# A change to a kernel

A Trainium2 kernel in Tile for eight cores. Each change is traced through the code before it is run; then its result is given, and at the end why.

## The inputs

From the reference program:

~~~python
D_MODEL = 1024
BATCH = 1
SEQ = 512
DEPTH = 1
CHUNK = 64
EPS = 1e-6
LRU_WIDTH = D_MODEL
LRU_BLOCKS = 16
LRU_BLOCK = LRU_WIDTH // LRU_BLOCKS
CONV_WIDTH = 4
LRU_C = 8.0
N_Q_HEADS = 16
N_KV_HEADS = 4
HEAD_DIM = 64
Q_GROUP = N_Q_HEADS // N_KV_HEADS
ATTN_WIDTH = N_Q_HEADS * HEAD_DIM
KV_WIDTH = N_KV_HEADS * HEAD_DIM
WINDOW = 128
WINDOW_CHUNKS = WINDOW // CHUNK
ROPE_THETA = 500000.0
ROPE_DIM = HEAD_DIM // 4
PEER_HEADS = 8
N_KEYS = 128
N_EXPERTS = N_KEYS * N_KEYS
PEER_QDIM = 256
PEER_HALF = PEER_QDIM // 2
PEER_TOPK = 16
PEER_TOKEN_BLOCK = 128
IN_SPLITS = [LRU_WIDTH, LRU_WIDTH, ATTN_WIDTH, KV_WIDTH, KV_WIDTH, D_MODEL, D_MODEL]
IN_COLS = sum(IN_SPLITS)
IN_OFFSETS = [int(o) for o in np.cumsum(IN_SPLITS)[:-1]]
kernel_name = "hybrid_rglru_swa_peer_block"
_drawn_inputs = setup_float32
def setup_float32(seed: int = 0) -> dict:
    key = jax.random.key(0)
    ks = jax.random.split(key, 24)
    f32 = jnp.float32
    L = DEPTH
    def nrm(k, shape, scale):
        return jax.random.normal(k, shape, f32) * scale
    a0 = jax.random.uniform(ks[10], (L, LRU_WIDTH), f32, 0.9, 0.999)
    return {
        "x": nrm(ks[0], (BATCH, SEQ, D_MODEL), 1.0),
        "norm_mix_g": 1.0 + nrm(ks[1], (L, D_MODEL), 0.02),
        "w_in": nrm(ks[2], (L, D_MODEL, IN_COLS), D_MODEL ** -0.5),
        "b_in": nrm(ks[3], (L, IN_COLS), 0.02),
        "conv_w": nrm(ks[4], (L, CONV_WIDTH, LRU_WIDTH), CONV_WIDTH ** -0.5),
        "conv_b": nrm(ks[5], (L, LRU_WIDTH), 0.02),
        "w_rg": nrm(ks[6], (L, LRU_BLOCKS, LRU_BLOCK, LRU_BLOCK), LRU_BLOCK ** -0.5),
        "b_rg": nrm(ks[7], (L, LRU_BLOCKS, LRU_BLOCK), 0.02),
        "w_ig": nrm(ks[8], (L, LRU_BLOCKS, LRU_BLOCK, LRU_BLOCK), LRU_BLOCK ** -0.5),
        "b_ig": nrm(ks[9], (L, LRU_BLOCKS, LRU_BLOCK), 0.02),
        "lru_L": jnp.log(a0) - jnp.log1p(-a0),
        "q_norm_g": 1.0 + nrm(ks[11], (L, HEAD_DIM), 0.02),
        "k_norm_g": 1.0 + nrm(ks[12], (L, HEAD_DIM), 0.02),
        "attn_sinks": nrm(ks[13], (L, N_Q_HEADS), 0.5),
        "w_o_lru": nrm(ks[14], (L, LRU_WIDTH, D_MODEL), LRU_WIDTH ** -0.5),
        "w_o_attn": nrm(ks[15], (L, ATTN_WIDTH, D_MODEL), ATTN_WIDTH ** -0.5),
        "w_out": nrm(ks[16], (L, D_MODEL, D_MODEL), D_MODEL ** -0.5),
        "norm_ffn_g": 1.0 + nrm(ks[17], (L, D_MODEL), 0.02),
        "peer_w_q": nrm(ks[18], (L, D_MODEL, PEER_HEADS * PEER_QDIM), D_MODEL ** -0.5),
        "peer_b_q": nrm(ks[19], (L, PEER_HEADS * PEER_QDIM), 0.02),
        "peer_sub_keys": nrm(ks[20], (L, PEER_HEADS, 2, N_KEYS, PEER_HALF), PEER_HALF ** -0.5),
        "peer_u": nrm(ks[21], (L, N_EXPERTS, D_MODEL), D_MODEL ** -0.5),
        "peer_v": nrm(ks[22], (L, N_EXPERTS, D_MODEL), 0.5),
    }
def setup_float32(seed=0):
    import zlib
    import numpy as np
    out = dict(_drawn_inputs(seed))
    spreads = {}
    factors = {'b_rg': 19.624, 'b_ig': 16.038, 'q_norm_g': 5.186, 'k_norm_g': 5.924, 'attn_sinks': 8.0}
    for name, (base, spread) in spreads.items():
        noise = np.random.default_rng([zlib.crc32(name.encode()), seed]).standard_normal(out[name].shape)
        drawn = base * np.exp(spread * noise) if base else spread * noise
        out[name] = __import__('jax').numpy.asarray(drawn.astype(out[name].dtype))
    for name, factor in factors.items():
        out[name] = (out[name] * factor).astype(out[name].dtype)
    return out
def setup_inputs():
    return {k: jnp.asarray(v).astype(jnp.bfloat16) for k, v in setup_float32(0).items()}
~~~

## The kernel

This version passes the check below. Lines that stand in the diff are not repeated here, as marked.

~~~python
import numpy as np
import ml_dtypes
from contextlib import ExitStack
import concourse.bass as bass
import concourse.tile as tile
from concourse import mybir
BF = mybir.dt.bfloat16
F32 = mybir.dt.float32
I32 = mybir.dt.int32
U16 = mybir.dt.uint16
ALU = mybir.AluOpType
AF = mybir.ActivationFunctionType
AX = mybir.AxisListType.X
ET = mybir.EngineType
EPS = 1e-6
ALL8 = ("core_a", "core_b", "hbm")
GROUPS = [list(range(8))]
SYNC = mybir.DependencyInfo(mybir.DependencyClass.Sync, mybir.DependencyReason.DATA)
def input_shard_spec():
    return {
        "conv_w": (None, None, ALL8),
        "conv_b": (None, ALL8),
        "w_rg": (None, ALL8, None, None),
        "b_rg": (None, ALL8, None),
        "w_ig": (None, ALL8, None, None),
        "b_ig": (None, ALL8, None),
        "lru_L": (None, ALL8),
        "attn_sinks": (None, ALL8),
        "peer_w_q": (None, None, ALL8),
        "peer_b_q": (None, ALL8),
        "peer_sub_keys": (None, ALL8, None, None, None),
        "peer_u": (None, ALL8, None),
        "peer_v": (None, ALL8, None),
    }
def _constants():
    pos = np.arange(512, dtype=np.float32)
    inv = np.float32(500000.0) ** (-np.arange(0, 16, 2, dtype=np.float32) / np.float32(16))
    ang = pos[:, None] * inv[None, :].astype(np.float32)
    cos, sin = np.cos(ang).T.astype(np.float32), np.sin(ang).T.astype(np.float32)
    cs = np.zeros((16, 2, 512), np.float32)
    cs[0:8, 0], cs[8:16, 0] = cos, cos
    cs[0:8, 1], cs[8:16, 1] = -sin, sin
    pt = np.zeros((128, 128), np.float32)
    blk = np.zeros((128, 128), np.float32)
    for h in (0, 64):
        blk[h:h + 64, h:h + 64] = 1.0
# ... lines 47 to 63 stand in the diff
    def exchange(dst, src, **kw):
        red = "reduce" in kw
        with tc.collective(replica_groups=GROUPS, shared_outs=[dst], shared_ins=[src] if red else [], sems=1) as cc:
            (r,) = cc.sems
            inc = cc.remote_dma_broadcast_einops(dst, src, remote_sem=r, **kw)
            cc.wait_inc(r, inc, acquire=[dst], acquire_for_writing=[src] if red else [])
    with ExitStack() as es:
        P0 = es.enter_context(tc.sbuf_pool(name="p0", bufs=1))
        PS = es.enter_context(tc.psum_pool(name="psum", bufs=8))
# ... lines 73 to 79 stand in the diff
        keysF = P0.tile([128, 2, 128], F32, name="keysF")
        wq = P0.tile([128, 8, 256], BF, name="wq")
# ... lines 82 to 88 stand in the diff
        v.memset(epsc[:, 0:1], EPS)
        v.memset(epsc[:, 1:2], 1e-30)
        v.memset(epsc[:, 2:3], 1.0)
        eps_b, tiny_b, one_b = epsc[:, 0:1], epsc[:, 1:2], epsc[:, 2:3]
        FR = ExitStack()
        PF = FR.enter_context(tc.sbuf_pool(name="front", bufs=1))
        PW = FR.enter_context(tc.sbuf_pool(name="wmix", bufs=1))
# ... lines 96 to 104 stand in the diff
        wrg = PF.tile([128, 2, 128], BF, name="wrg")
        sinkb = PF.tile([128, 1], BF, name="sinkb")
        sink = PF.tile([128, 1], F32, name="sink")
        wol = PW.tile([128, 8, 1024], BF, name="wol")
        woa = PW.tile([128, 8, 1024], BF, name="woa")
        wout = PW.tile([128, 8, 1024], BF, name="wout")
# ... lines 111 to 162 stand in the diff
        gp.dma_start(out=rows[6:7, :], in_=ins["b_ig"].rearrange("o b e -> o (b e)"))
        gp.dma_start(out=rows[7:8, :], in_=ins["lru_L"][:, :])
        for j in range(2):
            gp.dma_start(out=rows[8:9, j * 64:(j + 1) * 64], in_=ins["q_norm_g"][:, :])
# ... lines 167 to 172 stand in the diff
        for h in range(2):
            gp.dma_start(out=sinkb[h * 64:(h + 1) * 64, :], in_=ins["attn_sinks"][:, h:h + 1].to_broadcast([64, 1]))
        gm = PF.tile([128, 8], F32, name="gm")
        hb = PF.tile([128, 12], F32, name="hb")
        gs = PF.tile([128, 2], F32, name="gs")
        Ct = PF.tile([128, 2, 512], F32, name="Ct")
        Pq = PF.tile([128, 2, 128], F32, name="Pq")
        lnr = PF.tile([128, 512], F32, name="lnr")
        rbc = PF.tile([128, 512], F32, name="rbc")
        rmsr = PF.tile([1, 512], BF, name="rmsr")
        qk = PF.tile([128, 2, 512], F32, name="qk")
        qks = PF.tile([128, 2, 512], BF, name="qks")
        rsq = PF.tile([128, 2, 512], F32, name="rsq")
        qn = PF.tile([128, 512], F32, name="qn")
        kn = PF.tile([128, 576], F32, name="kn")
        vT = PF.tile([64, 576], BF, name="vT")
        P = PF.tile([128, 8, 128], BF, name="P")
        PT = PF.tile([128, 8, 128], BF, name="PT")
        vw = PF.tile([128, 8, 64], BF, name="vw")
        mx = PF.tile([128, 8], F32, name="mx")
        nmx = PF.tile([128, 8], F32, name="nmx")
        den = PF.tile([128, 8], F32, name="den")
        esk = PF.tile([128, 8], F32, name="esk")
        rec = PF.tile([128, 8], F32, name="rec")
        lx = PF.tile([128, 515], F32, name="lx")
        xc = PF.tile([128, 512], F32, name="xc")
        xcb = PF.tile([128, 512], BF, name="xcb")
        thr_ = PF.tile([128, 512], F32, name="th_r")
        thi = PF.tile([128, 512], F32, name="th_i")
# ... lines 202 to 207 stand in the diff
        ysL = P0.tile([128, 8, 3, 64], BF, name="ysL")
        yrL = P0.tile([128, 8, 3, 64], BF, name="yrL")
# ... lines 210 to 248 stand in the diff
        cw, cbias, gffn, bq = vec[:, 0:4], vec[:, 4:5], vec[:, 10:18], vec[:, 18:20]
        v.tensor_scalar(hb[:, 0:2], vec[:, 5:7], 0.5, None, ALU.mult)
        sc.activation(hb[:, 2:3], vec[:, 7:8], AF.Abs)
        sc.activation(hb[:, 2:3], hb[:, 2:3], AF.Exp, scale=-1.0)
        sc.activation(hb[:, 2:3], hb[:, 2:3], AF.Ln, bias=one_b)
        v.tensor_scalar(hb[:, 3:4], vec[:, 7:8], 0.0, None, ALU.min)
        v.tensor_tensor(hb[:, 4:5], hb[:, 3:4], hb[:, 2:3], ALU.subtract)
        v.tensor_scalar(hb[:, 5:6], hb[:, 4:5], 4.0, None, ALU.mult)
        v.tensor_scalar(hb[:, 6:7], hb[:, 4:5], -4.0, None, ALU.mult)
        hb_rg, hb_ig, ls4, nls4 = hb[:, 0:1], hb[:, 1:2], hb[:, 5:6], hb[:, 6:7]
        v.memset(hb[:, 8:9], float(0.5 * np.log(0.5)))
        lnh = hb[:, 8:9]
        v.tensor_copy(sink[:], sinkb[:])
        v.tensor_scalar(gs[:, 0:1], vec[:, 8:9], 0.125, None, ALU.mult)
        v.tensor_copy(gs[:, 1:2], vec[:, 9:10])
        for j in range(2):
            gp.tensor_scalar(Pq[:, j, :], pmat, gs[:, j:j + 1], None, ALU.mult)
# ... lines 266 to 298 stand in the diff
            v.tensor_tensor(t2[:], p_r[j][:], St, ALU.mult)
# ... lines 300 to 323 stand in the diff
            for h in range(2):
                hp = slice(h * 64, (h + 1) * 64)
                pe.matmul(S[n // 4][hp, (n % 4) * 128:(n % 4 + 1) * 128], qn[hp, n * 64:(n + 1) * 64], kn[hp, n * 64:n * 64 + 128], start=True, stop=True)
        v.memset(S[0][:, 0:64], -1e30)
        p_vt = ps(BF, 1024)
        for n in range(8):
            pe.transpose(p_vt[:, n * 64:(n + 1) * 64], vT[:, n * 64:n * 64 + 128], ident[0:64, 0:64])
        for hf in range(2):
# ... lines 332 to 337 stand in the diff
            sc.activation(esk[:, cs], nmx[:, cs], AF.Exp, bias=sink[:, 0:1])
            v.tensor_tensor(den[:, cs], den[:, cs], esk[:, cs], ALU.add)
            v.reciprocal(rec[:, cs], den[:, cs])
            v.tensor_tensor(P[:, cs, :], P[:, cs, :], rec[:, cs].unsqueeze(2).to_broadcast([128, 4, 128]), ALU.mult)
# ... lines 342 to 355 stand in the diff
            for m in range(4):
                pe.transpose(p_t[:, m * 128:(m + 1) * 128], P[:, hf * 4 + m, :], ident)
            v.tensor_copy(PT[:, hf * 4:hf * 4 + 4, :].rearrange("p a b -> p (a b)"), p_t[:, 0:512])
        for n in range(8):
            for h in range(2):
# ... lines 361 to 367 stand in the diff
        exchange(yrA[:], ysA[:], rearrange="R p S f -> S p R f")
        f3 = lambda t: t[:].rearrange("p (a b) -> p a b", a=8)
        m1 = P0.tile([128, 8, 64], F32, name="m1")
        m2 = P0.tile([128, 8, 64], F32, name="m2")
        mg = P0.tile([128, 8, 64], BF, name="mg")
        hsq = P0.tile([128, 8, 64], BF, name="hsq")
        rh = P0.tile([128, 64], F32, name="rh")
# ... lines 375 to 390 stand in the diff
        p_hs = ps()
        for k in range(8):
            pe.matmul(p_hs[:, 0:64], ones, hsq[:, k, :], start=(k == 0), stop=(k == 7))
        sc.activation(rh[:], p_hs[:, 0:64], AF.Ln, scale=1.0 / 1024, bias=eps_b)
        sc.activation(rh[:], rh[:], AF.Exp, scale=-0.5)
# ... lines 396 to 420 stand in the diff
            p_qq = ps()
            for k in range(8):
# ... lines 423 to 428 stand in the diff
        for bk in range(2):
            p_sc = ps()
            for b in range(4):
                tt, j = bk * 2 + b // 2, b % 2
                pe.matmul(p_sc[:, b * 128:(b + 1) * 128], q2[:, j, tt * 128:(tt + 1) * 128], keysF[:, j, :], start=True, stop=True)
            v.scalar_tensor_tensor(enc[:, bk * 4:(bk + 1) * 4, :].bitcast(I32), p_sc[:].rearrange("p (a b) -> p a b", a=4).bitcast(I32), -128,
                                   iota_lo[:].unsqueeze(1).to_broadcast([128, 4, 128]), ALU.bitwise_and, ALU.bitwise_or)
            for b in range(bk * 4, bk * 4 + 4):
# ... lines 437 to 449 stand in the diff
        idxf = PB.tile([128, 8, 16], F32, name="idxf")
        code1 = PB.tile([128, 4, 16], F32, name="code1")
        v.tensor_scalar(idxi[:], top[:].bitcast(I32), 127, None, ALU.bitwise_and)
        v.tensor_copy(idxf[:], idxi[:])
        s4 = top[:].rearrange("p (h a) k -> p h a k", a=2)
        i4 = idxf[:].rearrange("p (h a) k -> p h a k", a=2)
        v.tensor_scalar(code1[:], i4[:, :, 0, :], 128.0, 8192.0, ALU.mult, ALU.add)
        cand = PB.tile([128, 4, NC], F32, name="cand")
        ctmp = PB.tile([128, 4, NC], F32, name="ctmp")
        codes = PB.tile([128, 4, NC], F32, name="codes")
        off = 0
        for a0, na, nb in SEGS:
            w = na * nb
            for dst, A_, B_ in ((cand, s4[:, :, 0, :], s4[:, :, 1, :]), (codes, code1[:], i4[:, :, 1, :])):
                if nb == 1:
                    v.tensor_tensor(dst[:, :, off:off + w], A_[:, :, a0:a0 + na], B_[:, :, 0:1].to_broadcast([128, 4, na]), ALU.add)
                elif na == 1:
                    v.tensor_tensor(dst[:, :, off:off + w], A_[:, :, a0:a0 + 1].to_broadcast([128, 4, nb]), B_[:, :, 0:nb], ALU.add)
                else:
                    v.tensor_tensor(dst[:, :, off:off + w].rearrange("p h (a b) -> p h a b", a=na),
                                    A_[:, :, a0:a0 + na].unsqueeze(3).to_broadcast([128, 4, na, nb]),
                                    B_[:, :, 0:nb].unsqueeze(2).to_broadcast([128, 4, na, nb]), ALU.add)
            off += w
        best = PB.tile([128, 4, 16], F32, name="best")
        for h in range(4):
            v.max(best[:, h, 0:8], cand[:, h, :])
            v.match_replace(ctmp[:, h, :], best[:, h, 0:8], cand[:, h, :], -3e38)
            v.max(best[:, h, 8:16], ctmp[:, h, :])
        ex = PB.tile([128, 4, NC], F32, name="ex")
        sel = PB.tile([128, 4, NC], F32, name="sel")
        zz = PB.tile([128, 4], F32, name="zz")
        word = PB.tile([128, 4, NC], I32, name="word")
        wb = word[:].bitcast(BF).rearrange("p h (c two) -> p h c two", two=2)
        wu = word[:].bitcast(U16).rearrange("p h (c two) -> p h c two", two=2)
# ... lines 484 to 490 stand in the diff
        v.reciprocal(zz[:], zz[:])
        v.tensor_tensor(wb[:, :, :, 0], ex[:], bc(zz[:].unsqueeze(2)), ALU.mult)
        w16 = PB.tile([128, 4, 16], F32, name="w16")
        wf = word[:].bitcast(F32)
        for h in range(4):
            v.max(w16[:, h, 0:8], wf[:, h, :])
            v.match_replace(ctmp[:, h, :], w16[:, h, 0:8], wf[:, h, :], -1.0)
            v.max(w16[:, h, 8:16], ctmp[:, h, :])
        w16b = w16[:].rearrange("p h k -> p (h k)").bitcast(BF).rearrange("p (c two) -> p c two", two=2)
        w16u = w16[:].rearrange("p h k -> p (h k)").bitcast(U16).rearrange("p (c two) -> p c two", two=2)
        eid = PB.tile([128, 3, 64], U16, name="eid")
        slot = PB.tile([128, 3, 64], BF, name="slot")
        v.tensor_scalar(eid[:, 0, :], w16u[:, :, 1], 8192.0, None, ALU.subtract)
        v.tensor_scalar(eid[:, 1, :], eid[:, 0, :], 7, None, ALU.logical_shift_right)
        v.tensor_scalar(eid[:, 2, :], eid[:, 0, :], 127, None, ALU.bitwise_and)
        v.tensor_copy(slot[:, 0, :], w16b[:, :, 0])
        v.tensor_copy(slot[:, 1:3, :], eid[:, 1:3, :])
        sS = PB.tile([16, 8, 3, 64], BF, name="sS")
        sT = PB.tile([128, 3, 64], BF, name="sT")
        for c in range(3):
            p_sl = ps(BF, 1024)
            for tt in range(4):
# ... lines 513 to 520 stand in the diff
            OI = PP.tile([128, 128, 16], BF, tag="OI", name="OI")
            bt = lambda r: sT[:, r, tk].unsqueeze(1).to_broadcast([128, 128, 16])
# ... lines 523 to 561 stand in the diff
~~~

## The check

Each version is built for the chip and then run in the instruction-level simulator with its race detector on. The run must end, and the outputs must be finite and agree with the reference within bounds. A version can fail by a data race, a semaphore race, a deadlock, NaN or inf, wrong values, a read of memory that it has not written, or a refusal by the build. The simulator fills memory that was never written with NaN and refuses most reads of bytes that still belong to an earlier tile. Tile gives a tile its slot at its first write; tiles of one tag take their slots in the order in which the code first writes them, while other ready work may be reordered; a deadlock over slots is found when the kernel is built.

## Change 1, to the kernel above

~~~diff
--- before.py
+++ after.py
@@ -47,17 +47,21 @@
         for m in range(8):
             pt[h + m + 8, h + m] = 1.0
             pt[h + m, h + m + 8] = 1.0
-    own = (np.arange(128)[:, None] // 16 == np.arange(8)[None, :]).astype(np.float32)
-    f = np.concatenate([pt, np.eye(128, dtype=np.float32), own], axis=1)
+    f = np.concatenate([pt, np.eye(128, dtype=np.float32)], axis=1)
+    sel = np.zeros((8, 64, 4, 128), ml_dtypes.bfloat16)
+    for r in range(8):
+        for t in range(64):
+            sel[r, t, t // 16, r * 16 + t % 16] = 1.0
     b = np.concatenate([np.eye(128), blk, np.ones((128, 128))], axis=1).astype(ml_dtypes.bfloat16)
-    return cs, np.ascontiguousarray(f), np.ascontiguousarray(b)
+    return cs, np.ascontiguousarray(f), np.ascontiguousarray(b), sel.reshape(8 * 64, 512)
 def kernel(tc, ins, outs):
     nc = tc.nc
     v, sc, gp, pe, sy = nc.vector, nc.scalar, nc.gpsimd, nc.tensor, nc.sync
     out = outs[0]
-    cs_np, cf_np, cb_np = _constants()
+    cs_np, cf_np, cb_np, sel_np = _constants()
     cs_d = nc.inline_tensor(cs_np, name="cs_tab")
     cf_d = nc.inline_tensor(cf_np, name="cf_tab")
+    sel_d = nc.inline_tensor(sel_np, name="sel_tab")
     cb_d = nc.inline_tensor(cb_np, name="cb_tab")
     def after(a, b):
         tc.add_manual_dep(a.ins, b.ins.name, SYNC, reason="order")
@@ -73,7 +77,7 @@
         def ps(dt=F32, n=512):
             return PS.tile([128, n], dt, tag="mm", name="mm")
         cb = P0.tile([128, 384], BF, name="cb")
-        cf = P0.tile([128, 264], F32, name="cf")
+        cf = P0.tile([128, 256], F32, name="cf")
         vec = P0.tile([128, 32], F32, name="vec")
         UTa = P0.tile([128, 8, 1024], BF, name="UTa")
         keysT = P0.tile([128, 2, 128], BF, name="keysT")
@@ -82,7 +86,7 @@
         iota_lo = P0.tile([128, 128], I32, name="iota_lo")
         xown = P0.tile([128, 8, 64], F32, name="xown")
         hT = P0.tile([128, 8, 64], F32, name="hT")
-        own = P0.tile([128, 1], F32, name="own")
+        selo = P0.tile([64, 4, 128], BF, name="selo")
         ident, onesblk, ones = cb[:, 0:128], cb[:, 128:256], cb[:, 256:384]
         pmat, identF = cf[:, 0:128], cf[:, 128:256]
         epsc = P0.tile([128, 4], F32, name="epsc")
@@ -96,9 +100,10 @@
         rows = PF.tile([28, 128], BF, name="rows")
         rowg = PF.tile([8, 128], BF, name="rowg")
         xT = PF.tile([128, 8, 512], BF, name="xT")
-        wA = PF.tile([128, 8, 768], BF, name="wA")
-        wH = PF.tile([128, 8, 832], BF, name="wH")
-        wL = PF.tile([128, 8, 256], BF, name="wL")
+        warm = PF.tile([128, 512], BF, name="warm")
+        wA = PF.tile([128, 8, 832], BF, name="wA")
+        xh = PF.tile([128, 8, 512], BF, name="xh")
+        xl = PF.tile([128, 8, 512], BF, name="xl")
         sqx = PF.tile([128, 8, 512], BF, name="sqx")
         tab = PF.tile([128, 2, 512], F32, name="tab")
         brow = PF.tile([1, 832], BF, name="brow")
@@ -111,52 +116,48 @@
         x = ins["x"][0]
         w_in = ins["w_in"][0].rearrange("(k p) c -> p k c", p=128)
         b_in = ins["b_in"]
+        v.memset(warm[:], 0.0)
         gp.memset(tab[:, 0, :], 1.0)
         gp.memset(tab[:, 1, :], 0.0)
         gp.memset(wrg[:], 0.0)
-        gp.iota(iota_lo[:], [[1, 128]], base=0, channel_multiplier=0)
         with tc.manual_schedule(engines={ET.SP}):
             sy.dma_start(out=rowg[:], in_=ins["norm_mix_g"][0].rearrange("(k p) -> k p", p=128))
             sy.dma_start(out=cb[:], in_=cb_d[:, :])
-            for k in range(4):
-                sy.dma_start_transpose(out=xT[:, k, :], in_=x[:, k * 128:(k + 1) * 128])
+            sy.dma_start_transpose(out=xT[:, 0:4, :], in_=x[:, 0:512])
             pid = sy.partition_id()
             kvc = sy.snap(pid // 2)
             def load_w(lo, n, col):
                 sy.dma_start(out=wA[:, :, lo:lo + n], in_=w_in[:, :, bass.ds(col, n)])
-            load_w(256, 128, pid * 128)
-            for k in range(4, 8):
-                sy.dma_start_transpose(out=xT[:, k, :], in_=x[:, k * 128:(k + 1) * 128])
+            def load_b(lo, n, col):
+                sy.dma_start(out=brow[0:1, lo:lo + n], in_=b_in[:, bass.ds(col, n)])
             load_w(0, 128, pid * 128 + 2048)
             load_w(128, 64, kvc * 64 + 3072)
-            sy.dma_start(out=brow[0:1, 320:448], in_=b_in[:, bass.ds(pid * 128, 128)])
-            sy.dma_start(out=brow[0:1, 0:128], in_=b_in[:, bass.ds(pid * 128 + 2048, 128)])
-            for j in range(2):
-                sy.dma_start(out=brow[0:1, 128 + 64 * j:192 + 64 * j], in_=b_in[:, bass.ds(kvc * 64 + 3072, 64)])
+            sy.dma_start_transpose(out=xT[:, 4:8, :], in_=x[:, 512:1024])
+            load_w(320, 128, pid * 128)
+            load_b(0, 128, pid * 128 + 2048)
+            load_b(128, 64, kvc * 64 + 3072)
+            load_b(192, 64, kvc * 64 + 3072)
+            load_b(320, 128, pid * 128)
             sy.dma_start(out=cf[:], in_=cf_d[:, :])
-            load_w(384, 128, pid * 128 + 1024)
-            sy.dma_start(out=brow[0:1, 448:576], in_=b_in[:, bass.ds(pid * 128 + 1024, 128)])
-            load_w(192, 64, kvc * 64 + 3328)
-            sy.dma_start(out=brow[0:1, 256:320], in_=b_in[:, bass.ds(kvc * 64 + 3328, 64)])
-            load_w(512, 128, pid * 128 + 3584)
-            sy.dma_start(out=brow[0:1, 576:704], in_=b_in[:, bass.ds(pid * 128 + 3584, 128)])
-            load_w(640, 128, pid * 128 + 4608)
-            sy.dma_start(out=brow[0:1, 704:832], in_=b_in[:, bass.ds(pid * 128 + 4608, 128)])
-            sy.dma_start_transpose(out=keysT[:].rearrange("p a b -> p (a b)"), in_=ins["peer_sub_keys"][0].rearrange("h a k d -> (h a k) d"))
-            for k in range(8):
-                sy.dma_start_transpose(out=UTa[:, k, :], in_=ins["peer_u"][0, 0:1024, k * 128:(k + 1) * 128])
-            chain = []
+            sy.dma_start(out=selo[:].rearrange("p c r -> p (c r)"), in_=sel_d[bass.ds(pid * 64, 64), :])
+            load_w(256, 64, kvc * 64 + 3328)
+            load_w(448, 128, pid * 128 + 1024)
+            load_w(576, 128, pid * 128 + 3584)
+            load_w(704, 128, pid * 128 + 4608)
+            load_b(256, 64, kvc * 64 + 3328)
+            load_b(448, 128, pid * 128 + 1024)
+            load_b(576, 128, pid * 128 + 3584)
+            load_b(704, 128, pid * 128 + 4608)
+            chain = [sy.dma_start_transpose(out=keysT[:].rearrange("p a b -> p (a b)"), in_=ins["peer_sub_keys"][0].rearrange("h a k d -> (h a k) d"))]
             for wt, nm in ((wol, "w_o_lru"), (woa, "w_o_attn"), (wout, "w_out")):
                 src = ins[nm][0].rearrange("(k p) c -> p k c", p=128)
                 for q in range(4):
                     d = sy.dma_start(out=wt[:, q * 2:(q + 1) * 2, :], in_=src[:, q * 2:(q + 1) * 2, :])
-                    if len(chain) >= 2:
-                        after(d, chain[-2])
+                    if len(chain) >= 3:
+                        after(d, chain[-3])
                     chain.append(d)
             d = sy.dma_start(out=wq[:], in_=ins["peer_w_q"][0].rearrange("(k p) c -> p k c", p=128))
-            after(d, chain[-2])
-        for h in (0, 64):
-            gp.dma_start(out=tab[h:h + 16, :, :], in_=cs_d[:, :, :])
+            after(d, chain[-3])
         gp.dma_start(out=rows[0:4, :], in_=ins["conv_w"][0])
         gp.dma_start(out=rows[4:5, :], in_=ins["conv_b"][:, :])
         gp.dma_start(out=rows[5:6, :], in_=ins["b_rg"].rearrange("o b e -> o (b e)"))
@@ -167,6 +168,8 @@
             gp.dma_start(out=rows[9:10, j * 64:(j + 1) * 64], in_=ins["k_norm_g"][:, :])
         gp.dma_start(out=rows[10:18, :], in_=ins["norm_ffn_g"][0].rearrange("(k p) -> k p", p=128))
         gp.dma_start(out=rows[18:20, :], in_=ins["peer_b_q"][0].rearrange("(k p) -> k p", p=128))
+        for h in (0, 64):
+            gp.dma_start(out=tab[h:h + 16, :, :], in_=cs_d[:, :, :])
         for n, wname in enumerate(("w_rg", "w_ig")):
             for b in range(2):
                 gp.dma_start(out=wrg[b * 64:(b + 1) * 64, n, b * 64:(b + 1) * 64], in_=ins[wname][0, b])
@@ -202,6 +205,8 @@
         TT = PF.tile([128, 512], F32, name="TT")
         l1 = PF.tile([128, 512], F32, name="l1")
         lg = PF.tile([128, 512], F32, name="lg")
+        lgu = PF.tile([128, 512], F32, name="lgu")
+        lgt = PF.tile([128, 512], F32, name="lgt")
         gt = [PF.tile([128, 512], F32, name=f"gt{j}") for j in range(2)]
         ysA = P0.tile([128, 8, 64], BF, name="ysA")
         yrA = P0.tile([128, 8, 64], BF, name="yrA")
@@ -210,39 +215,47 @@
         gp.memset(kn[:, 0:64], 0.0)
         gp.memset(vT[:, 0:64], 0.0)
         gp.memset(lx[:, 0:3], 0.0)
+        gp.iota(iota_lo[:], [[1, 128]], base=0, channel_multiplier=0)
         vpid = nc.vector.partition_id()
-        ORD = ExitStack()
-        ORD.enter_context(tc.manual_schedule(engines={ET.Activation, ET.PE}))
+        es.enter_context(tc.manual_schedule(engines={ET.Activation, ET.PE}))
         sc.preload_act_table_set("natural_log_exp_and_others")
+        p_w = ps()
+        for n in range(8):
+            pe.matmul(p_w[:], warm[:, 0:128], warm[:], start=True, stop=True)
         p_g = ps(BF, 1024)
         pe.transpose(p_g[:, 0:8], rowg[:], ident[0:8, 0:8])
         v.tensor_copy(gm[:], p_g[:, 0:8])
         for k in range(8):
-            v.tensor_scalar(wH[:, k, 320:448], wA[:, k, 256:384], gm[:, k:k + 1], None, ALU.mult)
-        p_ss, p_x, p_q, p_k = ps(), ps(), ps(), ps()
-        for k in range(8):
-            if k % 3 == 2:
+            gk = gm[:, k:k + 1]
+            if k in (2, 5):
                 gp.tensor_tensor(sqx[:, k, :], xT[:, k, :], xT[:, k, :], ALU.mult)
             else:
                 sc.activation(sqx[:, k, :], xT[:, k, :], AF.Square)
-            pe.matmul(p_x[:], wH[:, k, 320:448], xT[:, k, :], start=(k == 0), stop=False)
-        for k in range(8):
-            gk = gm[:, k:k + 1]
-            v.tensor_scalar(wH[:, k, 0:128], wA[:, k, 0:128], gk, None, ALU.mult)
-            wk2 = wA[:, k, 128:192].unsqueeze(1).to_broadcast([128, 2, 64])
-            h2 = wH[:, k, 128:256].rearrange("p (a b) -> p a b", a=2)
-            v.tensor_scalar(h2, wk2, gk, None, ALU.mult)
-            v.scalar_tensor_tensor(wL[:, k, 0:128], wA[:, k, 0:128], gk, wH[:, k, 0:128], ALU.mult, ALU.subtract)
-            v.scalar_tensor_tensor(wL[:, k, 128:256].rearrange("p (a b) -> p a b", a=2), wk2, gk, h2, ALU.mult, ALU.subtract)
-        for k in range(8):
-            pe.matmul(p_ss[:], ones, sqx[:, k, :], start=(k == 0), stop=(k == 7))
-        sc.activation(lnr[:], p_ss[:], AF.Ln, scale=1.0 / 1024, bias=eps_b)
-        sc.activation(rmsr[:], lnr[0:1, :], AF.Exp, scale=0.5)
-        sc.activation(rbc[:], lnr[:], AF.Exp, scale=-0.5)
-        for k in range(8):
-            pe.matmul(p_q[:], wH[:, k, 0:128], xT[:, k, :], start=(k == 0), stop=False)
-            pe.matmul(p_k[:], wH[:, k, 128:256], xT[:, k, :], start=(k == 0), stop=False)
-        pe.matmul(p_x[:], brow[0:1, 320:448], rmsr[:], start=False, stop=True)
+            if k % 2:
+                sc.activation(xh[:, k, :], xT[:, k, :], AF.Copy, scale=gk)
+            else:
+                v.tensor_scalar(xh[:, k, :], xT[:, k, :], gk, None, ALU.mult)
+            v.scalar_tensor_tensor(xl[:, k, :], xT[:, k, :], gk, xh[:, k, :], ALU.mult, ALU.subtract)
+        v.tensor_copy(wA[:, :, 192:256], wA[:, :, 128:192])
+        p_ss, p_x, p_q, p_k = ps(), ps(), ps(), ps()
+        for hf in range(2):
+            K = range(hf * 4, hf * 4 + 4)
+            for k in K:
+                pe.matmul(p_ss[:], ones, sqx[:, k, :], start=(k == 0), stop=(k == 7))
+            if hf:
+                sc.activation(lnr[:], p_ss[:], AF.Ln, scale=1.0 / 1024, bias=eps_b)
+                sc.activation(rmsr[:], lnr[0:1, :], AF.Exp, scale=0.5)
+                sc.activation(rbc[:], lnr[:], AF.Exp, scale=-0.5)
+                for k in range(8):
+                    pe.matmul(p_x[:], wA[:, k, 320:448], xh[:, k, :], start=(k == 0), stop=False)
+            for xx in (xh, xl):
+                for k in K:
+                    pe.matmul(p_q[:], wA[:, k, 0:128], xx[:, k, :], start=(k == 0 and xx is xh), stop=False)
+                    pe.matmul(p_k[:], wA[:, k, 128:256], xx[:, k, :], start=(k == 0 and xx is xh), stop=False)
+                if hf and xx is xh:
+                    pe.matmul(p_x[:], brow[0:1, 320:448], rmsr[:], start=False, stop=True)
+        pe.matmul(p_q[:], brow[0:1, 0:128], rmsr[:], start=False, stop=True)
+        pe.matmul(p_k[:], brow[0:1, 128:256], rmsr[:], start=False, stop=True)
         p_r = ps(BF, 1024)
         pe.transpose(p_r[:, 0:20], rows[0:20, :], ident[0:20, 0:20])
         v.tensor_copy(vec[:, 0:20], p_r[:, 0:20])
@@ -266,33 +279,24 @@
             gp.tensor_scalar(Ct[:, j, :], tab[:, 0, :], gs[:, j:j + 1], None, ALU.mult)
         St = tab[:, 1, :]
         v.tensor_tensor(lx[:, 3:515], p_x[:], rbc[:], ALU.mult)
+        v.tensor_tensor(qk[:, 0, :], p_q[:], rbc[:], ALU.mult)
+        v.tensor_tensor(qk[:, 1, :], p_k[:], rbc[:], ALU.mult)
         v.tensor_scalar(xc[:], lx[:, 0:512], cw[:, 0:1], cbias, ALU.mult, ALU.add)
         for k in range(1, 4):
             v.scalar_tensor_tensor(xc[:], lx[:, k:k + 512], cw[:, k:k + 1], xc[:], ALU.mult, ALU.add)
         v.tensor_copy(xcb[:], xc[:])
-        for k in range(8):
-            pe.matmul(p_q[:], wL[:, k, 0:128], xT[:, k, :], start=False, stop=False)
-            pe.matmul(p_k[:], wL[:, k, 128:256], xT[:, k, :], start=False, stop=False)
-        pe.matmul(p_q[:], brow[0:1, 0:128], rmsr[:], start=False, stop=True)
-        pe.matmul(p_k[:], brow[0:1, 128:256], rmsr[:], start=False, stop=True)
+        p_s, p_r = [ps(), ps()], [ps(), ps()]
+        for j in range(2):
+            sc.activation(qks[:, j, :], qk[:, j, :], AF.Square)
+            pe.matmul(p_s[j][:], onesblk, qks[:, j, :], start=True, stop=True)
+        for j in range(2):
+            pe.matmul(p_r[j][:], Pq[:, j, :], qk[:, j, :], start=True, stop=True)
         p_rg, p_ig = ps(), ps()
         pe.matmul(p_rg[:], wrg[:, 0, :], xcb[:], start=True, stop=True)
         pe.matmul(p_ig[:], wrg[:, 1, :], xcb[:], start=True, stop=True)
-        sc.preload_act_table_set("gelu_apprx_tanh_and_others")
-        sc.activation(thr_[:], p_rg[:], AF.Tanh, scale=0.5, bias=hb_rg)
-        sc.activation(thi[:], p_ig[:], AF.Tanh, scale=0.5, bias=hb_ig)
-        sc.activation(TT[:], thr_[:], AF.Tanh, scale=nls4, bias=nls4)
-        sc.preload_act_table_set("natural_log_exp_and_others")
-        v.tensor_tensor(qk[:, 0, :], p_q[:], rbc[:], ALU.mult)
-        v.tensor_tensor(qk[:, 1, :], p_k[:], rbc[:], ALU.mult)
-        p_s, p_r = [None, None], [None, None]
-        for j in range(2):
-            sc.activation(qks[:, j, :], qk[:, j, :], AF.Square)
-            p_s[j], p_r[j] = ps(), ps()
-            pe.matmul(p_s[j][:], onesblk, qks[:, j, :], start=True, stop=True)
-            pe.matmul(p_r[j][:], Pq[:, j, :], qk[:, j, :], start=True, stop=True)
         for j in range(2):
             sc.activation(rsq[:, j, :], p_s[j][:], AF.Ln, scale=1.0 / 64, bias=eps_b)
+        for j in range(2):
             sc.activation(rsq[:, j, :], rsq[:, j, :], AF.Exp, scale=-0.5)
             gp.tensor_tensor(qk[:, j, :], qk[:, j, :], Ct[:, j, :], ALU.mult)
             t2 = PF.tile([128, 512], F32, name=f"t2{j}")
@@ -300,24 +304,28 @@
             v.tensor_tensor(qk[:, j, :], qk[:, j, :], t2[:], ALU.add)
             dst = qn[:] if j == 0 else kn[:, 64:576]
             v.tensor_tensor(dst, qk[:, j, :], rsq[:, j, :], ALU.mult)
-        for k in range(8):
-            v.tensor_scalar(wH[:, k, 256:320], wA[:, k, 192:256], gm[:, k:k + 1], None, ALU.mult)
-            v.tensor_scalar(wH[:, k, 448:832], wA[:, k, 384:768], gm[:, k:k + 1], None, ALU.mult)
+        sc.preload_act_table_set("exp_and_others")
+        sc.activation(thr_[:], p_rg[:], AF.Tanh, scale=0.5, bias=hb_rg)
+        sc.activation(TT[:], thr_[:], AF.Tanh, scale=nls4, bias=nls4)
+        sc.activation(thi[:], p_ig[:], AF.Tanh, scale=0.5, bias=hb_ig)
+        sc.activation(thr_[:], thr_[:], AF.Exp, scale=ls4, bias=ls4)
         def proj(lo, m):
             t = ps()
             for k in range(8):
-                pe.matmul(t[0:m, :], wH[:, k, lo:lo + m], xT[:, k, :], start=(k == 0), stop=False)
+                pe.matmul(t[0:m, :], wA[:, k, lo:lo + m], xh[:, k, :], start=(k == 0), stop=False)
             pe.matmul(t[0:m, :], brow[0:1, lo:lo + m], rmsr[:], start=False, stop=True)
             return t
         p_v = proj(256, 64)
         v.tensor_tensor(vT[:, 64:576], p_v[0:64, :], rbc[0:64, :], ALU.mult)
         p_lg = proj(448, 128)
         v.tensor_tensor(lg[:], p_lg[:], rbc[:], ALU.mult)
-        sc.activation(thr_[:], thr_[:], AF.Exp, scale=ls4, bias=ls4)
+        sc.activation(lgu[:], lg[:], AF.Square)
+        gp.tensor_scalar(lgu[:], lgu[:], 0.044715, 1.0, ALU.mult, ALU.add)
+        gp.tensor_tensor(lgu[:], lgu[:], lg[:], ALU.mult)
+        sc.preload_act_table_set("natural_log_exp_and_others")
         sc.activation(l1[:], TT[:], AF.Ln, bias=one_b)
         sc.activation(TT[:], TT[:], AF.Ln, bias=tiny_b)
         v.tensor_tensor(l1[:], TT[:], l1[:], ALU.subtract)
-        sc.activation(l1[:], l1[:], AF.Exp, scale=0.5, bias=lnh)
         v.scalar_tensor_tensor(xc[:], thi[:], 1.0, xc[:], ALU.add, ALU.mult)
         S = [ps(), ps()]
         for n in range(8):
@@ -332,6 +340,11 @@
             cs = slice(hf * 4, hf * 4 + 4)
             v.tensor_reduce(mx[:, cs], S[hf][:].rearrange("p (a b) -> p a b", a=4), AX, ALU.max)
             v.tensor_scalar(nmx[:, cs], mx[:, cs], sink[:, 0:1], -1.0, ALU.max, ALU.mult)
+        sc.preload_act_table_set("exp_and_others")
+        sc.activation(l1[:], l1[:], AF.Exp, scale=0.5, bias=lnh)
+        p_gt = [proj(576 + 128 * j, 128) for j in range(2)]
+        for hf in range(2):
+            cs = slice(hf * 4, hf * 4 + 4)
             for m in range(4):
                 n = hf * 4 + m
                 sc.activation(P[:, n, :], S[hf][:, m * 128:(m + 1) * 128], AF.Exp, bias=nmx[:, n:n + 1], accum_out=den[:, n:n + 1])
@@ -342,14 +355,14 @@
         v.tensor_copy(vw[:].rearrange("p a b -> p (a b)"), p_vt[:, 0:512])
         v.tensor_tensor(xc[:], xc[:], l1[:], ALU.mult)
         v.tensor_tensor_scan(l1[:], thr_[:], xc[:], 0.0, ALU.mult, ALU.add)
-        p_gt = [proj(576 + 128 * j, 128) for j in range(2)]
         for j in range(2):
             v.tensor_tensor(gt[j][:], p_gt[j][:], rbc[:], ALU.mult)
-        sc.preload_act_table_set("gelu_apprx_tanh_and_others")
-        sc.activation(lg[:], lg[:], AF.Gelu_apprx_tanh)
-        v.tensor_tensor(ysL[:, :, 0, :], l1[:].rearrange("p (a b) -> p a b", a=8), lg[:].rearrange("p (a b) -> p a b", a=8), ALU.mult)
-        for j in range(2):
-            sc.activation(ysL[:, :, 1 + j, :], gt[j][:].rearrange("p (a b) -> p a b", a=8), AF.Tanh, scale=0.5)
+        f8 = lambda t: t[:].rearrange("p (a b) -> p a b", a=8)
+        sc.activation(lgt[:], lgu[:], AF.Tanh, scale=0.7978845608028654)
+        for j in range(2):
+            sc.activation(ysL[:, :, 1 + j, :], f8(gt[j]), AF.Tanh, scale=0.5)
+        v.scalar_tensor_tensor(lg[:], lgt[:], 1.0, lg[:], ALU.add, ALU.mult)
+        v.scalar_tensor_tensor(ysL[:, :, 0, :], f8(l1), 0.5, f8(lg), ALU.mult, ALU.mult)
         p_y = ps()
         for hf in range(2):
             p_t = ps(BF, 1024)
@@ -361,7 +374,6 @@
                 pe.matmul(p_y[h * 64:(h + 1) * 64, n * 64:(n + 1) * 64], vw[:, n, :], PT[:, n, h * 64:(h + 1) * 64], start=True, stop=True)
         v.tensor_copy(ysA[:].rearrange("p a b -> p (a b)"), p_y[:])
         v.tensor_copy(xown[:], xT[:, :, bass.ds(vpid * 64, 64)])
-        v.tensor_copy(own[:], cf[:, bass.ds(vpid + 256, 1)])
         v.tensor_copy(keysF[:], keysT[:])
         fl = lambda t: t[:].rearrange("p s a t -> p s (a t)")
         exchange(fl(yrL), fl(ysL), rearrange="R p S f -> S p R f")
@@ -375,16 +387,22 @@
         hn = P0.tile([128, 8, 64], BF, name="hn")
         def mix(w, src):
             t = ps()
+            mm0 = None
             for n in range(8):
                 for k in range(8):
-                    pe.matmul(t[:, n * 64:(n + 1) * 64], w[:, k, n * 128:(n + 1) * 128], src(k), start=(k == 0), stop=(k == 7))
-            return t
-        p_ol = mix(wol, lambda k: yrL[:, k, 0, :])
+                    mm = pe.matmul(t[:, n * 64:(n + 1) * 64], w[:, k, n * 128:(n + 1) * 128], src(k), start=(k == 0), stop=(k == 7))
+                    mm0 = mm0 or mm
+            return t, mm0
+        p_ol, _ = mix(wol, lambda k: yrL[:, k, 0, :])
         v.scalar_tensor_tensor(m1[:], yrL[:, :, 1, :], 1.0, f3(p_ol), ALU.add, ALU.mult)
-        p_oa = mix(woa, lambda k: yrA[:, k, :])
+        p_oa, mma = mix(woa, lambda k: yrA[:, k, :])
+        usrc = ins["peer_u"][0]
+        for q in range(2):
+            d = sy.dma_start_transpose(out=UTa[:, q * 4:(q + 1) * 4, :], in_=usrc[0:1024, q * 512:(q + 1) * 512])
+            after(d, mma)
         v.scalar_tensor_tensor(m2[:], yrL[:, :, 2, :], 1.0, f3(p_oa), ALU.add, ALU.mult)
         v.tensor_tensor(mg[:], m1[:], m2[:], ALU.add)
-        p_h = mix(wout, lambda k: mg[:, k, :])
+        p_h, _ = mix(wout, lambda k: mg[:, k, :])
         v.scalar_tensor_tensor(hT[:], f3(p_h), 0.5, xown[:], ALU.mult, ALU.add)
         sc.preload_act_table_set("natural_log_exp_and_others")
         sc.activation(hsq[:], hT[:], AF.Square)
@@ -396,25 +414,28 @@
         v.tensor_tensor(m1[:], hT[:], gffn.unsqueeze(2).to_broadcast([128, 8, 64]), ALU.mult)
         v.tensor_tensor(hn[:], m1[:], rh[:].unsqueeze(1).to_broadcast([128, 8, 64]), ALU.mult)
         sc.preload_act_table_set("gelu_apprx_tanh_and_others")
-        ORD.close()
         FR.close()
         PB = es.enter_context(tc.sbuf_pool(name="back", bufs=1, reuse_waits="tile"))
+        PP = es.enter_context(tc.sbuf_pool(name="piece", bufs=2, reuse_waits="tile"))
         hnr = PB.tile([128, 8, 8, 64], BF, name="hnr")
         UTb = PB.tile([128, 8, 1024], BF, name="UTb")
         V = PB.tile([128, 16, 1024], BF, name="V")
         act = PB.tile([128, 16, 4, 128], BF, name="act")
-        hres = PB.tile([128, 4, 1024], F32, name="hres")
         iota_e = PB.tile([128, 128, 16], BF, name="iota_e")
+        hrow = PB.tile([64, 1024], BF, name="hrow")
         gp.iota(iota_e[:], [[1, 128], [0, 16]], base=0, channel_multiplier=0, allow_small_or_imprecise_dtypes=True)
         exchange(hnr[:].rearrange("p r k t -> p r (k t)"), hn[:].rearrange("p k t -> p (k t)"), repeat="R p f -> S p R f")
-        for c in range(4):
-            hrep = PB.tile([128, 8, 8, 16], F32, tag="hrep", name="hrep")
-            gp.tensor_copy(hrep[:], hT[:, :, c * 16:(c + 1) * 16].unsqueeze(2).to_broadcast([128, 8, 8, 16]))
-            for g in range(2):
-                p_ht = ps()
-                for k in range(4):
-                    pe.transpose(p_ht[:, k * 128:(k + 1) * 128], hrep[:, g * 4 + k].rearrange("p r t -> p (r t)"), identF)
-                sc.activation(hres[:, c, g * 512:(g + 1) * 512], p_ht[:], AF.Copy, scale=own[:, 0:1])
+        def u_tile(i):
+            p_a = ps()
+            U_, ii = (UTa, i) if i < 8 else (UTb, i - 8)
+            for k in range(8):
+                pe.matmul(p_a[:], U_[:, k, ii * 128:(ii + 1) * 128], hnr[:, :, k, :], start=(k == 0), stop=(k == 7))
+            sc.activation(act[:, i].rearrange("p c (r t) -> p r c t", r=8), p_a[:].rearrange("p (r c t) -> p r c t", r=8, c=4), AF.Gelu_apprx_tanh)
+        for g in range(2):
+            p_ht = ps()
+            for k in range(4):
+                pe.transpose(p_ht[0:64, k * 128:(k + 1) * 128], hT[:, g * 4 + k, :], identF)
+            sc.activation(hrow[:, g * 512:(g + 1) * 512], p_ht[0:64, :], AF.Copy)
         q2 = PB.tile([128, 2, 512], F32, name="q2")
         first = None
         for j in range(2):
@@ -423,6 +444,16 @@
                 mm = pe.matmul(p_qq[:], wq[:, k, j * 128:(j + 1) * 128], hnr[:, :, k, :], start=(k == 0), stop=(k == 7))
                 first = first or mm
             v.tensor_scalar(q2[:, j, :], p_qq[:], bq[:, j:j + 1], None, ALU.add)
+        u_tile(0)
+        vsrc = ins["peer_v"][0].rearrange("(i p) d -> p i d", p=128)
+        for q in range(2):
+            d = sy.dma_start_transpose(out=UTb[:, q * 4:(q + 1) * 4, :], in_=usrc[1024:2048, q * 512:(q + 1) * 512])
+            after(d, first)
+        vl = []
+        for q in range(8):
+            d = sy.dma_start(out=V[:, q * 2:(q + 1) * 2, :], in_=vsrc[:, q * 2:(q + 1) * 2, :])
+            after(d, vl[-2] if q > 1 else first)
+            vl.append(d)
         enc = PB.tile([128, 8, 128], F32, name="enc")
         tmp = PB.tile([128, 8, 128], F32, name="tmp")
         top = PB.tile([128, 8, 16], F32, name="top")
@@ -437,13 +468,8 @@
                 v.max(top[:, b, 0:8], enc[:, b, :])
                 v.match_replace(tmp[:, b, :], top[:, b, 0:8], enc[:, b, :], -3e38)
                 v.max(top[:, b, 8:16], tmp[:, b, :])
-        vsrc = ins["peer_v"][0].rearrange("(i p) d -> p i d", p=128)
-        for k in range(8):
-            d = sy.dma_start_transpose(out=UTb[:, k, :], in_=ins["peer_u"][0, 1024:2048, k * 128:(k + 1) * 128])
-            after(d, first)
-        for q in range(8):
-            d = sy.dma_start(out=V[:, q * 2:(q + 1) * 2, :], in_=vsrc[:, q * 2:(q + 1) * 2, :])
-            after(d, first)
+        for i in range(1, 5):
+            u_tile(i)
         SEGS = ((0, 1, 16), (1, 1, 8), (2, 2, 5), (4, 4, 3), (8, 8, 1))
         NC = 54
         idxi = PB.tile([128, 8, 16], I32, name="idxi")
@@ -484,7 +510,11 @@
         bc = lambda ap: ap.to_broadcast([128, 4, NC])
         v.tensor_tensor(ex[:], cand[:], bc(best[:, :, 0:1]), ALU.subtract)
         v.tensor_tensor(sel[:], cand[:], bc(best[:, :, 15:16]), ALU.is_ge)
+        sc.preload_act_table_set("exp_and_others")
         sc.activation(ex[:], ex[:], AF.Exp)
+        sc.preload_act_table_set("gelu_apprx_tanh_and_others")
+        for i in range(5, 8):
+            u_tile(i)
         v.tensor_tensor(wu[:, :, :, 1], codes[:], sel[:], ALU.mult)
         v.tensor_tensor(ex[:], ex[:], sel[:], ALU.mult)
         v.tensor_reduce(zz[:], ex[:], AX, ALU.add)
@@ -513,8 +543,8 @@
                 pe.transpose(p_sl[0:16, tt * 128:(tt + 1) * 128], slot[:, c, tt * 16:(tt + 1) * 16], ident)
             v.tensor_copy(sS[:, :, c, :], p_sl[0:16, 0:512].rearrange("p (s t) -> p s t", s=8))
         exchange(sT[:].rearrange("p c t -> p (c t)"), sS[:].rearrange("p s c t -> p s (c t)"), rearrange="R k S f -> S (R k) f")
-        PP = es.enter_context(tc.sbuf_pool(name="piece", bufs=2, reuse_waits="tile"))
         Gr = [PB.tile([128, 8, 16, 16], BF, name=f"Gr{c}") for c in range(4)]
+        UN = {0: (8, 9, 10), 1: (11, 12), 2: (13, 14), 3: (15,)}
         for c in range(4):
             tk = slice(c * 16, (c + 1) * 16)
             OJ = PP.tile([128, 128, 16], BF, tag="OJ", name="OJ")
@@ -523,39 +553,33 @@
             v.tensor_tensor(OJ[:], iota_e[:], bt(2), ALU.is_equal)
             v.tensor_tensor(OI[:], iota_e[:], bt(1), ALU.is_equal)
             v.tensor_tensor(OI[:], OI[:], bt(0), ALU.mult)
+            for i in UN[c]:
+                u_tile(i)
             Gs = PP.tile([128, 8, 16, 16], BF, name="Gs")
             for t4 in range(4):
                 p_G = ps()
                 for u in range(4):
                     pe.matmul(p_G[:, u * 128:(u + 1) * 128], OJ[:, :, t4 * 4 + u], OI[:, :, t4 * 4 + u], start=True, stop=True)
                 dst = Gs[:, :, :, t4 * 4:(t4 + 1) * 4].rearrange("p s i t -> p t s i")
-                srcp = p_G[:].rearrange("p (t s i) -> p t s i", t=4, s=8)
-                if t4 % 2:
-                    sc.activation(dst, srcp, AF.Copy)
-                else:
-                    v.tensor_copy(dst, srcp)
+                sc.activation(dst, p_G[:].rearrange("p (t s i) -> p t s i", t=4, s=8), AF.Copy)
             g2 = lambda t: t[:].rearrange("p s i t -> p s (i t)")
             exchange(g2(Gr[c]), g2(Gs), rearrange="R p S f -> S p R f")
-        for i in range(16):
-            p_a = ps()
-            U_, ii = (UTa, i) if i < 8 else (UTb, i - 8)
-            for k in range(8):
-                pe.matmul(p_a[:], U_[:, k, ii * 128:(ii + 1) * 128], hnr[:, :, k, :], start=(k == 0), stop=(k == 7))
-            sc.activation(act[:, i].rearrange("p c (r t) -> p r c t", r=8), p_a[:].rearrange("p (r c t) -> p r c t", r=8, c=4), AF.Gelu_apprx_tanh)
+        oview = out[0].rearrange("(r c q) d -> c r q d", r=8, c=4)
         for c in range(4):
             for e in range(4):
                 ie = slice(e * 4, e * 4 + 4)
                 a4 = act[:, ie, c, :].rearrange("p i (r t) -> p i r t", r=8)
                 v.tensor_tensor(a4, a4, Gr[c][:, :, ie, :].rearrange("p r i t -> p i r t"), ALU.mult)
-            Rp = PP.tile([128, 1024], BF, tag="OJ", name="Rp")
-            p_o = [ps(), ps()]
-            for i in range(16):
-                for d in range(2):
-                    pe.matmul(p_o[d][:], act[:, i, c, :], V[:, i, d * 512:(d + 1) * 512], start=(i == 0), stop=(i == 15))
             for d in range(2):
-                v.tensor_tensor(Rp[:, d * 512:(d + 1) * 512], p_o[d][:], hres[:, c, d * 512:(d + 1) * 512], ALU.add)
-            acc = PP.tile([16, 1024], BF, name="acc")
-            gat = PP.tile([128, 1024], BF, tag="OI", name="gat")
-            exchange(acc[:], Rp[:], reduce="R (S q) f -> S q f", op=ALU.add)
-            exchange(gat[:], acc[:], repeat="R q f -> S (R q) f")
-            sy.dma_start(out=out[0].rearrange("(r c q) d -> c r q d", r=8, c=4)[c], in_=gat[:])
+                ds_ = slice(d * 512, (d + 1) * 512)
+                p_o = ps()
+                pe.matmul(p_o[:], selo[:, c, :], hrow[:, ds_], start=True, stop=False)
+                for i in range(16):
+                    pe.matmul(p_o[:], act[:, i, c, :], V[:, i, ds_], start=False, stop=(i == 15))
+                Rp = PP.tile([128, 512], BF, tag="Rp", name="Rp")
+                acc = PP.tile([16, 512], BF, tag="acc", name="acc")
+                gat = PP.tile([128, 512], BF, tag="gat", name="gat")
+                v.tensor_copy(Rp[:], p_o[:])
+                exchange(acc[:], Rp[:], reduce="R (S q) f -> S q f", op=ALU.add)
+                exchange(gat[:], acc[:], repeat="R q f -> S (R q) f")
+                sy.dma_start(out=oview[c][:, :, ds_], in_=gat[:])
~~~

### Trace

1. Diff, in order.
- Constants: `own` goes, `sel` [8,64,4,128] bf16 comes. `cf` is 256 wide and `selo` [64,4,128] replaces `own`.
- `wA` grows to 832 columns; `xh`, `xl`, `warm` replace `wH`, `wL`.
- SP loads are reordered. Transposes cover four blocks each, the chain distance is 3, and the `UTa` load moves out.
- The `tab` DMAs and `iota_lo` move.
- `lgu`, `lgt` are added. Manual order of Activation and PE now lasts to the end.
- Projections use raw weights with scaled x. QK norms, tanh/exp sets, gelu and `p_gt` move.
- `mix` returns its first matmul, and `UTa` loads after `mma`.
- Back: `PP` opens earlier, `hrow` replaces `hres`, and `u_tile` is spread out.
- Tail: the residual comes through a matmul, in halves of 512 columns, with tags Rp, acc, gat.

2. Constants. `f` is 128+128=256 columns, matching `cf`. `sel.reshape(512, 512)` is read at rows pid*64..+64, giving 64 x 512, which is `selo` as [64,(4 128)]. For core r, t=0 gives c=0, column r*16; t=37 gives c=2, column r*16+5; t=63 gives c=3, column r*16+15. No remaining line reads the old `own`: `hres` was its only user and is deleted.

3. Columns of `wA`: q at 0:128, k at 128:192, copied to 192:256 by `v.tensor_copy(wA[:, :, 192:256], wA[:, :, 128:192])`, v at 256:320, x at 320:448, lg at 448:576, gates at 576:704 and 704:832. `brow` has the same offsets, with k loaded at both 128 and 192. The calls `proj(256, 64)`, `proj(448, 128)`, `proj(576 + 128 * j, 128)` match. Each slice has a writer before its reader.

4. Does a transpose into `xT[:, 0:4, :]` from `x[:, 0:512]` put column c at partition c%128, block c//128? Source 512x512 transposes to 512x512; the destination holds 128x4x512, the same count. For `UTa`, 1024x512 goes to 128x4x1024. The Trainium skill demands 2-byte data, an SBUF destination and partitions in multiples of 16; all hold. It does not say how the builder blocks a three-dimensional destination. The natural blocking is what the code expects. This stays a residual risk, not a finding.

5. Arithmetic of the projection. `xh` is g*x rounded, and `xl` is x*g-xh, for both engine variants of `xh`. `p_q` starts at hf=0, k=0, `xx is xh`; at hf=0 with xl start is False; at hf=1 all False. Bias matmuls close with stop=True. `p_ss` starts at k=0 and stops at k=7 across the two halves. `p_x` runs at hf=1 over all eight k and closes with brow. Each tile has its own bank, so no `first_mm` clears another group's bits. Q and K keep both parts, as in the former hi/lo weights; the others round x*g instead of w*g, comparable error.

6. Can in-order PE and Activation lock up at the front? `rmsr` needs `p_ss` finished, whose matmuls precede `p_x` on PE. The Activation squares and odd `xh` copies precede Ln and need only DMA and `gm`. No cycle there.

PSUM slots by first write: p_w 1, p_g 2, p_ss 3, p_x 4, p_q 5, p_k 6, p_r(vec) 7, p_s0 8, then p_s1, p_r0, p_r1, p_rg, p_ig. Slots of p_w, p_g, p_ss are free by then; p_rg needs p_x (read into `lx`), p_ig needs p_q (read into `qk`). All those reads lie earlier in code and depend on no later PE work. p_v takes p_k's slot, p_lg the vec one, S0 and S1 those of p_s, freed by Ln before the tanh block. p_vt and p_gt0 take p_r0 and p_r1, freed by DVE; p_gt1 takes p_rg's, freed by the first tanh. p_t tiles and p_y then take p_ig, p_v, p_lg. The order closes without a cycle. `p_w` has no reader; its eight matmuls overwrite it, and `warm` was memset.

7. Gate values. `TT` reads `thr_` before the in-place Exp on the same in-order engine, and Tile tracks the overlap. `l1` is Exp after the subtract. Gelu: lgu = (0.044715*lg²+1)*lg, tanh scaled by 0.79788, then (tanh+1)*lg, then l1*0.5*lg into `ysL[:, :, 0, :]`: the tanh approximation exactly. GpSimd touches only SBUF here. The skill's table-set page lists exp and tanh together in `exp_and_others`.

8. Space at the front peak, in bytes. P0: 768+1024+128+16384+512+1024+4096+512+2048+2048+1024+32+2048+6144+4096+3072+256 = 45216. Mix weights 49152. Front pool: the early tiles through `wrg` come to 53888; sink, gm, hb, gs about 128; Ct to `rsq` (with Pq, lnr, rbc, rmsr, qk, qks) 20480; qn, kn, vT 5504; P, PT, vw and the five small tiles 5280; lx, xc, xcb 5132; the two tanh tiles 4096; TT, l1, lg, lgu, lgt 10240; gt and t2 8192. That is 112940. Sum 207308 against about 208 KiB usable: about 5,500 left, more than small-tile rounding needs.

Back: P0 45216, PB about 120300, PP 2*(4096+4096+4096+1024+1024+1024)=30720, about 196200. It fits.

9. `UTa` late: transposes go after `mma`, PE's first matmul of the woa mix. `mm0 = mm0 or mm` keeps that first one. The reader `u_tile(0)` comes later and Tile orders it by the tile. Could transposes meet remote writes? Tile serializes transposes with remote sends; the skill's hang condition needs a transposing core that also sends, so the cycle is not closed locally.

10. Back order. PE: p_ht, q2, u_tile(0), p_sc, 1-4, 5-7, p_sl, then per c the `UN` tiles, p_G. `UN` is 8,9,10 / 11,12 / 13,14 / 15, so all sixteen act slices are written once. Activation's Exp on `ex` needs `p_sc` results only, and `p_sc` precedes tiles 1-4. Activation stalling there holds at most PSUM slots that later PE work wants; p_sc is already done. UTb waits `first`, which precedes `u_tile(0)`. V waits `first` or `vl[-2]`. No wait points forward.

11. Residual. `p_ht[0:64, ...]` is the transpose of [128,64] with a 128 identity: 64x128, four per 512-column bank. `hrow` copies rows 0:64 only, all written. Tail matmul: K=64, M=128, N=512, start=True over the full bank; then sixteen additions, stop at i=15. At c=1, core 3, partition 48+q receives hrow row 16+q, token 3*64+16+q, matching `"(r c q) d"`; other partitions receive zero. Summed over cores, each token gets its residual once. The extra bf16 rounding of the residual is about 2^-9 relative, the size of the existing Rp rounding.

12. Tail slots. Eight trips through Rp, acc, gat, two slots each. Trip 3 reuses trip 1's slots; `cc.wait_inc` acquires dst, and `acquire_for_writing=[src]` covers Rp. `acc` as the gather source and `gat` read by the output DMA are tile accesses. `oview[c][:, :, ds_]` is 8x16x512, the size of gat's 128x512.

13. Weighing. No certain fault emerged. The riskiest new access is the blocked transpose of step 4, which no page fully closes; next is whole-kernel manual order, closed by the slot walk and by `first` preceding `u_tile(0)`. Reads of `hrow` are closed by the copy from `p_ht[0:64, :]`. The forecast is that the version passes.

Verdict before the run: it passes the check (chance of passing: 77 in 100).

### Result

The version passed the check.

## Why change 1 passed

A near version read memory that it had not written, or went out of bounds:

~~~text
concourse.bass_interp.WorkerFailure: Worker process crashed during simulation: 1 (exit code 1), 2 (exit code 1), 3 (exit code 1), 4 (exit code 1), 5 (exit code 1), 6 (exit code 1), 7 (exit code 1), 8 (exit code 1)
Worker 1 raised RuntimeError: Attempt to read data for sbuf tensor rmsr_207 (id: 41) accessed memory that's uninitialized
(The other workers' errors are in this exception's `raised`, and on stderr.)
~~~

From that version to this one:

~~~diff
--- before.py
+++ after.py
@@ -244,4 +244,7 @@
                 pe.matmul(p_ss[:], ones, sqx[:, k, :], start=(k == 0), stop=(k == 7))
             if hf:
+                sc.activation(lnr[:], p_ss[:], AF.Ln, scale=1.0 / 1024, bias=eps_b)
+                sc.activation(rmsr[:], lnr[0:1, :], AF.Exp, scale=0.5)
+                sc.activation(rbc[:], lnr[:], AF.Exp, scale=-0.5)
                 for k in range(8):
                     pe.matmul(p_x[:], wA[:, k, 320:448], xh[:, k, :], start=(k == 0), stop=False)
@@ -257,7 +260,4 @@
         pe.transpose(p_r[:, 0:20], rows[0:20, :], ident[0:20, 0:20])
         v.tensor_copy(vec[:, 0:20], p_r[:, 0:20])
-        sc.activation(lnr[:], p_ss[:], AF.Ln, scale=1.0 / 1024, bias=eps_b)
-        sc.activation(rmsr[:], lnr[0:1, :], AF.Exp, scale=0.5)
-        sc.activation(rbc[:], lnr[:], AF.Exp, scale=-0.5)
         cw, cbias, gffn, bq = vec[:, 0:4], vec[:, 4:5], vec[:, 10:18], vec[:, 18:20]
         v.tensor_scalar(hb[:, 0:2], vec[:, 5:7], 0.5, None, ALU.mult)
~~~

The place most easily broken is `rmsr`. The change reorders the projection, and `pe.matmul(p_x[:], brow[0:1, 320:448], rmsr[:], start=False, stop=True)` now stands inside the `hf` loop, with the `p_q` and `p_k` bias matmuls right after the loop.

Tile takes dependencies from accesses in code order, so a read traced before any write has no producer to wait for. What keeps this right is `sc.activation(rmsr[:], lnr[0:1, :], AF.Exp, scale=0.5)` under `if hf:`. It stands after the last `p_ss` matmul (`stop=(k == 7)`) and before all three readers. `lnr` is written one line earlier from the finished sum.

The near version had those three activations after `v.tensor_copy(vec[:, 0:20], p_r[:, 0:20])`, below the three matmuls that read `rmsr`. Its run stopped with "sbuf tensor rmsr_207 (id: 41) accessed memory that's uninitialized". The message names the tensor, not the reader; the first reader in code is the `p_x` bias matmul, so that is the likely one. The rule comes from the message and the code.

The later matmuls in `proj` read `rmsr` too, but stand below the writer in both versions.

The trace in hindsight. Steps 3 and 6 come nearest: step 3 finds writers before readers, but only for the columns of `wA` and `brow`, and step 6 has "`rmsr` needs `p_ss` finished, whose matmuls precede `p_x` on PE". Step 6 asks only about a lock-up, though, and never states that the `rmsr` write stands before its bias matmuls, so the nearest fault is closed only by implication.

Step 6's list "p_x 4, p_q 5, p_k 6" is false as an order of first writes: `p_q` and `p_k` are first written at hf=0, and `p_x` only at hf=1, so `p_x` comes after both. Under the rotation of slots that the step assumes, `p_rg` then needs `p_q`, `p_ig` needs `p_k`, and `p_v` takes `p_x`'s slot, not `p_k`'s. The conclusion stands, since all three are read into `lx` and `qk` earlier in the code and those reads need no later PE work.

Step 9's "the cycle is not closed locally" leans on Tile keeping a core's transposes apart from its remote sends, which the printed code does not show.

The pass settles step 4's doubt about blocked transposes in the simulator; on a chip, not run.

To carry over. When a Tile change moves an accumulation's closing matmul earlier, check that the instruction writing each of its operands stands above it in the code, since a read traced before its write has nothing to wait for.
